# A change to a kernel

A Trainium2 kernel in raw Bass. Each change is traced through the code before it is run; then its result is given, and at the end why.

## The inputs

From the reference program:

~~~python
D_MODEL = 2048
BATCH = 1
SEQ = 256
DEPTH = 2
GRID_W = 64
EPS = 1e-6
ATT_HEADS = 8
ATT_KV_HEADS = 2
ATT_HEAD_DIM = D_MODEL // 16
ROPE_THETA = 10000.0
Q_BLOCK = 128
ML_HEADS = 4
ML_HEAD_DIM = D_MODEL // 8
ML_CHUNK = 128
CONV_W = 5
POOL_WINDOWS = (2, 4, 8, 16)
POOL_GROUPS = 4
POOL_DIM = D_MODEL // POOL_GROUPS
PEER_HEADS = 8
PEER_NKEYS = 128
PEER_EXPERTS = PEER_NKEYS * PEER_NKEYS
PEER_TOPK = 16
PEER_DKEY = 256
PEER_BLOCK = 128
N_EVEN = (DEPTH + 1) // 2
N_ODD = DEPTH // 2
ATT_Q = ATT_HEADS * ATT_HEAD_DIM
ATT_KV = ATT_KV_HEADS * ATT_HEAD_DIM
ML_W = ML_HEADS * ML_HEAD_DIM
N_GATE_COLS = 4 * ML_HEADS
MIX_W = ATT_Q + ML_W
IN_SPLITS = [ATT_Q, ATT_Q + ATT_KV, ATT_Q + 2 * ATT_KV, ATT_Q + 2 * ATT_KV + 2 * ML_W,
             ATT_Q + 2 * ATT_KV + 3 * ML_W, ATT_Q + 2 * ATT_KV + 4 * ML_W]
IN_WIDTH = ATT_Q + 2 * ATT_KV + 4 * ML_W + N_GATE_COLS
kernel_name = 'hybrid_gqa_mlstm_pool_peer_encoder'
_drawn_inputs = setup_inputs
def setup_inputs(seed: int = 0) -> dict:
    key = jax.random.key(seed)
    ks = jax.random.split(key, 20)
    f32 = jnp.float32
    nrm = lambda k, shape, scale: jax.random.normal(k, shape, f32) * scale
    gain = lambda k, shape: 1.0 + 0.02 * jax.random.normal(k, shape, f32)
    f_bias = jnp.linspace(3.0, 6.0, ML_HEADS, dtype=f32)
    zeros_h = jnp.zeros((ML_HEADS,), f32)
    gate_base = jnp.concatenate([zeros_h, f_bias, zeros_h, f_bias])
    return {
        'x': nrm(ks[0], (BATCH, SEQ, D_MODEL), 1.0),
        'norm_mix_g': gain(ks[1], (DEPTH, D_MODEL)),
        'norm_ffn_g': gain(ks[2], (DEPTH, D_MODEL)),
        'w_in': nrm(ks[3], (N_EVEN, D_MODEL, IN_WIDTH), D_MODEL ** -0.5),
        'b_gate': gate_base[None, :] + nrm(ks[4], (N_EVEN, N_GATE_COLS), 0.1),
        'conv_w': nrm(ks[5], (N_EVEN, CONV_W, 2 * ML_W), CONV_W ** -0.5),
        'q_gain': gain(ks[6], (N_EVEN, ATT_HEAD_DIM)),
        'k_gain': gain(ks[7], (N_EVEN, ATT_HEAD_DIM)),
        'ml_gain': gain(ks[8], (N_EVEN, ML_W)),
        'w_out': nrm(ks[9], (N_EVEN, MIX_W, D_MODEL), MIX_W ** -0.5),
        'pool_w': nrm(ks[10], (N_ODD, POOL_GROUPS, POOL_DIM, POOL_DIM), POOL_DIM ** -0.5),
        'layer_scale': gain(ks[11], (N_ODD, D_MODEL)),
        'peer_wq': nrm(ks[12], (DEPTH, D_MODEL, PEER_HEADS * PEER_DKEY), D_MODEL ** -0.5),
        'peer_keys': nrm(ks[13], (DEPTH, PEER_HEADS, 2, PEER_NKEYS, PEER_DKEY // 2), (PEER_DKEY // 2) ** -0.5),
        'peer_u': nrm(ks[14], (DEPTH, PEER_EXPERTS, D_MODEL), D_MODEL ** -0.5),
        'peer_v': nrm(ks[15], (DEPTH, PEER_EXPERTS, D_MODEL), PEER_HEADS ** -0.5),
        'norm_f': gain(ks[16], (D_MODEL,)),
    }
def setup_inputs(seed=0):
    import zlib
    import numpy as np
    out = dict(_drawn_inputs(seed))
    spreads = {}
    factors = {'q_gain': 4.66,
     'k_gain': 4.803,
     'layer_scale': 26.133,
     'norm_f': 24.415,
     'ml_gain': 10.47,
     'norm_ffn_g': 2.932}
    for name, (base, spread) in spreads.items():
        noise = np.random.default_rng([zlib.crc32(name.encode()), seed]).standard_normal(out[name].shape)
        drawn = base * np.exp(spread * noise) if base else spread * noise
        out[name] = __import__('jax').numpy.asarray(drawn.astype(out[name].dtype))
    for name, factor in factors.items():
        out[name] = (out[name] * factor).astype(out[name].dtype)
    return out
~~~

## The kernel

This version passes the check below. Parts that the changes do not touch are left out, as marked.

~~~python
import math
from contextlib import ExitStack
import concourse.bass as bass
from concourse import mybir
fp32 = mybir.dt.float32
u32 = mybir.dt.uint32
ALU = mybir.AluOpType
ACT = mybir.ActivationFunctionType
X = mybir.AxisListType.X
P = 128
D = 2048
TB = 2
S = TB * P
KC = D // P
LAYERS = 2
EPS = 1e-6
AH, AKV, AD = 8, 2, 128
# ... lines 18 to 20 left out
PH, PK, NK = 8, 16, 128
EXPERTS = NK * NK
NEG = -3.0e38
BANK = 512
R_AK = 0
# ... lines 26 to 34 left out
NO = D // BANK
MC = MD // P
HALF = KC // 2
WR = 3
UT0, UT1, UP = 6, 7, 3
VD, VG = 1024, D - 1024
VH = VD // 2
VR, DR = 8, 4
POOLW = (2, 4, 8, 16)
HK = PH * PK
BAND = (0, P - max(POOLW) // 2)
LAST_T0 = 16
# ... lines 47 to 50 left out
QT = 4
QUADS = P // QT
W_AT, V_AT, VD_AT, T_AT = 8192, 0, 4096, 40960
# ... lines 54 to 60 stand in the diff
            return ctx.enter_context(nc.sbuf_tensor(name, shape, dt))
        h = sb("h", [P, TB, D])
        xnT = sb("xnT", [P, KC, S])
        gB = sb("gB", [P, D])
        cst = sb("cst", [P, 9 * P])
        ident, tri_f, tri_b, ones = (cst[:, i * P:(i + 1) * P] for i in range(4))
        masks = cst[:, 4 * P:6 * P].rearrange("p (d r) -> p d r", d=2)
        rope_c = cst[:, 6 * P:7 * P].rearrange("p (t a f) -> p t a f", t=TB, a=2)
# ... lines 69 to 79 stand in the diff
        psum += [ctx.enter_context(nc.psum_tensor(f"bank{i}", [P, BANK], fp32)) for i in range(4, 8)]
        def carver(at, end):
            place = [at]
# ... lines 83 to 98 left out
        wqb = carver(W_AT + 2 * KC * P * 2, ARENA)(2, KC, 2 * P)
# ... lines 100 to 117 left out
        def ring(at, n):
            return [arena[:, at + i * D:at + (i + 1) * D] for i in range(n)]
        U = [ring(0, UT0), ring(W_AT + P * P, 2) + [fifth] + ring(0, 4)]
        UX = ring(UT0 * D, 2) + [gB[:, :]]
        UXT = [a.rearrange("p (c n) -> p c n", c=KC) for a in ring(OUT_AT + D, 2)]
        sT = carver(T_AT, ARENA)(3, P)
        wq_slots = [wqb[:, 0], wqb[:, 1]]
        xns = [xn0, xn1]
        place = [P]
        def spare(*shape):
            n = math.prod(shape)
            v = cst[:, place[0]:place[0] + n]
            place[0] += n
            assert place[0] <= 8 * P
            names = "abcd"[:len(shape)]
            return v if len(shape) == 1 else v.rearrange(
                f"p ({' '.join(names)}) -> p {' '.join(names)}", **{c: d for c, d in zip(names[:-1], shape[:-1])})
        gates = spare(GROUPS, PK)
        act = spare(TB, HK)
        diag = act.rearrange("p t (b n) -> p (t b) n", b=1)
# ... lines 138 to 143 stand in the diff
        vdense = carver(VD_AT, W_AT)(DR, VD)
        goh1 = gB[:, 0:2 * QT * P].rearrange("p (b i n) -> p b i n", b=2, i=QT)
        goh2 = gB[:, 2 * QT * P:4 * QT * P].rearrange("p (b i n) -> p b i n", b=2, i=QT)
        poolw = carver(W_AT, ARENA)(4, 4, BANK)
        carve = carver(OUT_AT + D, T_AT)
        PM = carve(4, TB, S)
        lsB = carve(D)
        ytmp = eq.rearrange("p q k a -> p (q k a)").rearrange("p (a b) -> p a b", a=2)
        idx_all = sb("idx_all", [P, GROUPS, PK], u32)
        i16 = sb("i16", [P, 4, PK], u32)
        pos = sb("pos", [P, TB, PK], u32)
        ab = sb("ab", [P, TB, 2, PK], u32)
        yT = carver(W_AT, ARENA)(KC, S)
        nrm0 = yT.rearrange("p a b -> p (a b)").rearrange("p (t d) -> p t d", t=TB)
        wslot = [carver(a, ARENA)(HALF, BANK) for a in (W_AT + KC * S, OUT_AT, OUT_AT + HALF * BANK)]
        raw = carver(0, W_AT)(TB, RAW)
        carve = carver(2 * W_AT, OUT_AT)
        mqkT = carve(2 * MH * MC, S + 2 * PAD)
        cv = carve(2, S)
# ... lines 163 to 182 left out
        aT = carve(AKV + AH, S)
        Pb = carve(2, S)
        PT = carve(2, 2, P)
        carve = carver(at, OUT_AT)
        kw = carve(TB, MH, MD)
        Csb = carve(2, MC, MD + 1)
        Isb = carve(2, MD + 1)
# ... lines 190 to 198 stand in the diff
            q_sq q_ms q_root rope_done atp_mm atp_ready sc_mm nmax p_exp p_ready pt_mm pt_ready pv_mm yt_ready
            s_mm a_ready at_mm at_ready c_mm c_ready i_mm i_ready n_mm comb_done
            y_sq y_ms y_root mo_sig hm_ready ymt_mm ymt_ready part_done part_added out_mm h_ready
            q_mm q_ready sc_done sc_free bd_ready ex_done idx_ready
            xp_ready ux_tp ux_ev ux_mm picked dot_done gelu_done w_ready st_mm st_ready hot_act hot_dve spread_mm spread_ev diag_ready diag_mm
            vd_used vacc_done dense_done acc_evac
            pool_mm pool_act pool_dve py_mm h1_ready fin_ready
# ... lines 206 to 208 left out
        ld_wq = [s["ld_wq0"], s["ld_wq1"]]
# ... lines 210 to 220 left out
        vd_got = [ctx.enter_context(nc.semaphore(f"vd_got{i}")) for i in range(DR)]
        gathered = [(0, hk) for hk in range(ND)]
        for i in range(HK - ND):
# ... lines 224 to 229 stand in the diff
            return r if r < 2 else r + 2
        class Steps:
            def __init__(self):
                self.n = 0
            def link(self, eng, ins):
                self.n += 1
                ins.then_inc(s["dve"], 1)
                eng.wait_ge(s["dve"], self.n)
# ... lines 238 to 243 left out
        LAST_HALF = 2 * N_IN + 2 * NO - 1 + WR
        def half_read(i):
            c, m = i // 2, i - 2 * N_IN
            if m >= NO:
                return s["out_mm"], m - NO + 1
# ... lines 249 to 257 left out
        def _(sp):
            def load_half(i, src):
                if i >= WR:
# ... lines 261 to 268 stand in the diff
                sp.dma_start(wq_slots[slot].rearrange("p k c -> p (k c)"), wq[L, hd]).then_inc(ld_wq[slot], 16)
            sp.dma_start(h[:, 0, :], x[0:P, :]).then_inc(s["ld_x0"], 16)
            gain(0)
            sp.dma_start(cst[:], consts).then_inc(s["ld_c"], 16)
            sp.dma_start(h[:, 1, :], x[P:S, :]).then_inc(s["ld_x1"], 16)
            for i in range(2):
                load_half(i, w_proj[i // 2, i % 2])
            sp.dma_start(wg, w_gates.rearrange("p (k c) -> p k c", k=KC)).then_inc(s["ld_small"], 16)
            sp.dma_start(bgB, b_gate.partition_broadcast(P)).then_inc(s["ld_small"], 16)
            sp.dma_start(cvw, conv_w).then_inc(s["ld_small"], 16)
            sp.dma_start(gB_q, q_gain.partition_broadcast(P)).then_inc(s["ld_small"], 16)
            sp.dma_start(gB_k, k_gain.partition_broadcast(P)).then_inc(s["ld_small"], 16)
            sp.dma_start(mlg, ml_gain.partition_broadcast(P)).then_inc(s["ld_small"], 16)
            for i in range(2, 2 * N_IN):
                load_half(i, w_proj[i // 2, i % 2])
                if i == 4:
                    gain(1)
            for m in range(2 * NO):
                load_half(2 * N_IN + m, w_out[m])
                if m == NO + 1:
                    sp.wait_ge(s["ymt_ready"], 2 * TB)
                    sp.wait_ge(s["yt_ready"], AU)
                    sp.dma_start(keysT, keys[0].rearrange("p (a n) -> p a n", a=2 * PH)).then_inc(s["ld_keys"], 16)
                    for hd in range(2):
                        load_wq(0, hd)
            sp.wait_ge(s["out_mm"], NO + 1)
# ... lines 295 to 302 stand in the diff
                    sp.wait_ge(s["dot_done"], (L + 1) * NDOT)
                sp.dma_start(vdense[:, n % DR], pvd[L][n]).then_inc(vd_got[n % DR], 16)
            for L in range(LAYERS):
                for hd in range(2, PH):
                    sp.wait_ge(s["q_mm"], EVENTS * L + hd + 1)
                    load_wq(L, hd)
                for n in range(NK):
# ... lines 310 to 326 stand in the diff
                    cols = slice(c * D // 2, (c + 1) * D // 2)
                    sp.dma_start(out[t * P:(t + 1) * P, cols], h[:, t, cols]).then_inc(s["out_done"], 16)
            sp.wait_ge(s["out_done"], 16 * 2 * TB)
        @block.gpsimd
        def _(pool):
            def row(n):
                return idx_all[:, n // PK, n % PK:n % PK + 1]
            def gather_u(L, n):
                if n % PK == 0:
                    pool.wait_ge(s["idx_ready"], ROUTES * (L + 1) if n // HK else ROUTES * L + n // PK + 1)
                if on_pe(n):
                    i = turns.index(n)
                    if i >= UP:
                        pool.wait_ge(s["ux_tp"], 4 * (L * NUX + i - UP + 1))
                    elif i == 2:
                        pool.wait_ge(s["xn_ready"], 4 * L + 4)
                    elif L:
                        pool.wait_ge(s["py_mm"], 8)
                    else:
                        pool.wait_ge(s["out_mm"], TB * NO)
# ... lines 347 to 351 left out
                if t == 0:
                    if d >= UT0:
                        pool.wait_ge(s["dot_done"], L * NDOT + d - UT0 + 1)
                    elif L == 0:
                        pool.wait_ge(s["out_mm"], TB * NO if d >= 4 else 1)
# ... lines 357 to 369 left out
            def gather_v(L, m):
                t, hk = gathered[m]
                if m >= VR + ND:
                    pool.wait_ge(s["vacc_done"], L * NV + m - VR - ND + 1)
# ... lines 374 to 386 left out
                    gather_u(L, n)
                for m in range(ROWS):
                    gather_v(L, m)
# ... lines 390 to 417 stand in the diff
                    activation(xnT[:, 4 * q:4 * q + 4, t * P:(t + 1) * P],
                               psum[turn_bank(o, t) + q][:, :].rearrange("p (a b) -> p a b", a=4), ACT.Copy
                               ).then_inc(s["xt_act"], 1)
            def evac_raw(r):
                for t in range(TB):
                    e.wait_ge(s["raw_done"], TB * r + t + 1)
                    activation(raw[:, t, r * BANK:(r + 1) * BANK], psum[4 + t][:, :], ACT.Copy
                               ).then_inc(s["raw_evac"], 1)
            e.wait_ge(s["one_set"], 1)
            for t in range(TB):
                norm(0, t)
# ... lines 429 to 433 left out
            activation(elog, eabs, ACT.Exp, scale=-1.0).then_inc(s["elog_done"], 1)
# ... lines 435 to 445 left out
            for t in range(TB):
                for i in range(AKV + AH):
                    if t + i:
                        e.wait_ge(s["q_sq"], (AKV + AH) * t + i)
                    activation(sqt[:, 0:AD], raw[:, t, R_AK + i * AD:R_AK + (i + 1) * AD], ACT.Square,
                               accum_out=sq1[:, t, i:i + 1]).then_inc(s["q_sq"], 1)
            e.wait_ge(s["q_ms"], 1)
            activation(sq1, sq1, ACT.Sqrt).then_inc(s["q_root"], 1)
            def silu(c):
                e.wait_ge(s["conv_done"], c + 1)
                activation(mqkT[:, c, PAD:PAD + S], cv[:, c % 2], ACT.Silu).then_inc(s["silu_done"], 1)
            def attention(i):
                if i < AU:
# ... lines 459 to 461 left out
                    activation(Pb[:, i % 2], psum[SC_BANK[i % 2]][:, 0:S], ACT.Exp,
                               bias=nmx[:, i % 2:i % 2 + 1], scale=AD ** -0.5,
                               accum_out=psm[:, i % 2:i % 2 + 1]).then_inc(s["p_exp"], 1)
                if 1 <= i <= AU:
# ... lines 466 to 469 left out
                    activation(PT[:, u % 2], psum[1][:, 0:S].rearrange("p (a b) -> p a b", a=2),
                               ACT.Copy).then_inc(s["pt_ready"], 1)
# ... lines 472 to 477 left out
            for g in range(8 * N_MQK):
# ... lines 479 to 488 left out
                if hf == 1:
                    e.wait_ge(s["mqk_done"], 4 * n + i + 1)
                    activation(mqkT[:, 4 * n + i, PAD:PAD + S], psum[4 + i][:, 0:S], ACT.Copy).then_inc(s["mqk_evac"], 1)
# ... lines 492 to 500 left out
            for t in range(TB):
                for hp in range(2):
                    e.wait_ge(s["ktp_done"], 2 * t + hp + 1)
                    for i in range(2):
                        hd = 2 * hp + i
                        activation(kw[:, t, hd], psum[6 + hp][:, i * MD:(i + 1) * MD], ACT.Copy,
                                   scale=expo[:, 32 + 4 * t + hd:33 + 4 * t + hd]).then_inc(s["kw_ready"], 1)
            evac_raw(N_QKV + 1)
            def mlstm(i):
                if i < MU:
                    for c in range(MC):
# ... lines 512 to 514 left out
                        activation(Csb[:, i % 2, c], psum[2 + c][:, 0:MD + 1], ACT.Copy).then_inc(s["c_ready"], 1)
                if i:
# ... lines 517 to 521 left out
                    activation(AT[:, u % 2], psum[1][:, 0:2 * P].rearrange("p (a b) -> p a b", a=2),
                               ACT.Copy).then_inc(s["at_ready"], 1)
# ... lines 524 to 527 left out
                    activation(Isb[:, u % 2], psum[2][:, 0:MD + 1], ACT.Copy,
                               scale=expo[:, w:w + 1]).then_inc(s["i_ready"], 1)
# ... lines 530 to 537 left out
            for t in range(TB):
                for hd in range(MH):
                    e.wait_ge(*((s["y_sq"], MH * t + hd) if t + hd else (s["q_sq"], TB * (AKV + AH))))
                    activation(sqt, hm[:, t, hd], ACT.Square, accum_out=sq2[:, t, hd:hd + 1]).then_inc(s["y_sq"], 1)
            e.wait_ge(s["y_ms"], 1)
            activation(sq2, sq2, ACT.Sqrt).then_inc(s["y_root"], 1)
# ... lines 544 to 568 left out
            def stage_xn(L, t):
                e.wait_ge(s["xn_ready"], 2 + 4 * L + t + 1)
                if t:
                    e.wait_ge(s["dot_done"], L * NDOT + ND0)
                else:
                    e.wait_ge(s["xt_act"], 4 * (2 + L))
                    e.wait_ge(s["xt_dve"], 4 * (2 + L))
                for n in range(4):
                    activation(psum[n][:, :], xns[t][:, n * BANK:(n + 1) * BANK], ACT.Copy).then_inc(s["xp_ready"], 1)
            def turn_u(L, i):
                if i >= 2:
                    e.wait_ge(s["ux_mm"], L * NUX + i - 1)
                for b in range(4):
                    e.wait_ge(s["ux_tp"], 4 * (L * NUX + i) + b + 1)
                    activation(UXT[i % 2][:, 4 * b:4 * b + 4], psum[4][:, :].rearrange("p (a b) -> p a b", a=4),
                               ACT.Copy).then_inc(s["ux_ev"], 1)
# ... lines 585 to 589 left out
            def turned(L, t):
                e.wait_ge(s["st_mm"], TB * L + t + 1)
                activation(sT, psum[6][:, 0:3 * P].rearrange("p (a b) -> p a b", a=3), ACT.Copy).then_inc(s["st_ready"], 1)
            def one_hots(L, q):
# ... lines 594 to 599 left out
                for x, oh in enumerate((oh1, oh2)):
                    for i in range(QT):
                        t = QT * q + i
                        ins = activation(oh[:, b, i], iota, ACT.Square, scale=-1.0, bias=sT[:, x, t:t + 1])
                    marks.append(mark(ins))
                for x, oh in enumerate((oh1, oh2)):
                    e.wait_ge(s["act"], marks[x])
                    flat = oh[:, b].rearrange("p i n -> p (i n)")
                    ins = activation(flat, flat, ACT.Relu, scale=-1.0, bias=1.0)
                e.wait_ge(s["act"], mark(ins))
                for i in range(QT):
                    t = QT * q + i
                    ins = activation(oh2[:, b, i], oh2[:, b, i], ACT.Copy, scale=sT[:, 2, t:t + 1])
                ins.then_inc(s["hot_act"], 1)
            def diagonal(L, i):
                if i >= DG:
                    e.wait_ge(s["diag_mm"], L * ND + i - DG + 1)
                activation(diag[:, i % DG], ident, ACT.Copy, scale=wv[:, 0, i:i + 1]).then_inc(s["diag_ready"], 1)
            def spread_out(L, t, q):
                e.wait_ge(s["spread_mm"], QUADS * (TB * L + t) + q + 1)
                activation(W[t][:, QT * q:QT * q + QT], psum[4 + q % 2][:, :].rearrange("p (a b) -> p a b", a=QT), ACT.Copy
# ... lines 621 to 630 stand in the diff
                route_exp(L, 0, 0, 1)
                if L:
                    norm(1 + 2 * L, 1)
                    route_q(L, 1, 0, 1)
                else:
                    route_q(L, 1, 0, 1)
                    norm(1 + 2 * L, 1)
# ... lines 638 to 660 left out
                gelu(L, 1)
                turned(L, 1)
                for q in range(QUADS):
# ... lines 664 to 689 stand in the diff
                    vec.scalar_tensor_tensor(dst[:, cols], h[:, t, cols], rs[:, tt], gB[:, cols], ALU.mult, ALU.mult
                                             ).then_inc(s["fin_ready" if o == 4 else "xn_ready"], 1)
            def evac_xt(o, t):
                for q in (1, 3):
                    v.wait_ge(s["tp_done"], 8 * o + 4 * t + q + 1)
                    vec.tensor_copy(xnT[:, 4 * q:4 * q + 4, t * P:(t + 1) * P],
                                    psum[turn_bank(o, t) + q][:, :].rearrange("p (a b) -> p a b", a=4)).then_inc(s["xt_dve"], 1)
            vec.memset(one, 1.0).then_inc(s["one_set"], 1)
            vec.memset(mqkT[:, :, 0:PAD], 0.0)
            link(vec.memset(mqkT[:, :, PAD + S:], 0.0))
            for t in range(TB):
                norm(0, t)
            for t in range(TB):
                evac_xt(0, t)
            v.wait_ge(s["ld_small"], 6 * 16)
            v.wait_ge(s["gates_mm"], 1)
            g_ps = psum[6][:, 0:TB * 4 * MH].rearrange("p (t c) -> p t c", t=TB)
            vec.tensor_tensor(gsb.rearrange("p t d x m -> p t (d x m)"), g_ps,
                              bgB.unsqueeze(1).to_broadcast([P, TB, 4 * MH]), ALU.add).then_inc(s["gsum"], 1)
# ... lines 709 to 751 left out
            vec.tensor_scalar(sq1, sq1, 1.0 / AD, EPS, ALU.mult, ALU.add).then_inc(s["q_ms"], 1)
            v.wait_ge(s["q_root"], 1)
            link(vec.reciprocal(sq1, sq1))
            for t in range(TB):
                for i in range(AKV + AH):
                    hv = raw[:, t, R_AK + i * AD:R_AK + (i + 1) * AD]
# ... lines 758 to 760 left out
            def rotate(t):
                n = AKV + AH
                src = raw[:, t, R_AK:R_AK + n * AD].rearrange("p (n a x f) -> p n a x f", n=n, a=2, x=2)
                dst = qkr.rearrange("p (n a x f) -> p n a x f", n=n, a=2, x=2)
# ... lines 765 to 825 left out
            vec.tensor_scalar(kk, kk, MD ** -0.5, None, ALU.mult).then_inc(s["kscaled"], 1)
            v.wait_ge(s["em_ready"], 1)
            for i in range(MU + 1):
                if i < MU:
# ... lines 830 to 833 left out
                    vec.tensor_tensor(A[:, i % 2], psum[0][:, 0:P].unsqueeze(1).to_broadcast([P, 2, P]),
                                      Em[:, t, :, hd], ALU.mult).then_inc(s["a_ready"], 1)
# ... lines 836 to 856 left out
            vec.tensor_scalar(sq2, sq2, 1.0 / MD, EPS, ALU.mult, ALU.add).then_inc(s["y_ms"], 1)
# ... lines 858 to 865 left out
            for t in range(TB):
                hf_ = hm[:, t].rearrange("p m c -> p (m c)")
                vec.tensor_tensor(hf_, hf_, raw[:, t, R_MO:RAW], ALU.mult).then_inc(s["hm_ready"], 1)
            for n in range(NO):
                v.wait_ge(s["part_done"], n + 1)
                hv = h[:, 1, n * BANK:(n + 1) * BANK]
                vec.tensor_tensor(hv, psum[4 + n][:, :], hv, ALU.add).then_inc(s["part_added"], 1)
            def add_mixer(t):
                if t:
                    v.wait_ge(s["part_added"], NO)
                for i in range(NO):
                    n = NO - 1 - i if t else i
                    v.wait_ge(s["out_mm"], NO * t + i + 1)
                    hv = h[:, t, n * BANK:(n + 1) * BANK]
                    vec.tensor_tensor(hv, psum[n][:, :], hv, ALU.add).then_inc(s["h_ready"], 1)
# ... lines 881 to 933 left out
            def route_experts(L, r, t0, t1):
# ... lines 935 to 952 left out
                vec.scalar_tensor_tensor(of_route(idx_all[:, :, :].rearrange("p (t g) k -> p t g k", t=TB), r, tsl),
                                         i1, float(NK), i2, ALU.mult, ALU.add).then_inc(s["idx_ready"], 1)
# ... lines 955 to 962 left out
            def dot(L, n):
# ... lines 964 to 972 left out
                vec.tensor_tensor_reduce(out=u, in0=u, in1=low[:, :] if staged else xns[t], scale=1.0, scalar=0.0, op0=ALU.mult, op1=ALU.add,
                                         accum_out=act[:, t, hk:hk + 1]).then_inc(s["dot_done"], 1)
            def pick(L, i):
# ... lines 976 to 979 left out
                vec.tensor_tensor_reduce(out=picked[:, i % 4], in0=psum[5][:, i % 4 * P:(i % 4 + 1) * P], in1=ident, scale=1.0, scalar=0.0,
                                         op0=ALU.mult, op1=ALU.add, accum_out=act[:, 0, n:n + 1]).then_inc(s["picked"], 1)
# ... lines 982 to 985 left out
            def add_v(L, j):
# ... lines 987 to 989 left out
                if j >= 2:
                    v.wait_ge(s["vacc_done"], L * NV + (j if gathered[m - 1][0] == t else j - 1))
                acc = h[:, t, VD:D]
                vec.scalar_tensor_tensor(acc, vslots[m % VR], wv[:, t, hk:hk + 1], acc, ALU.mult, ALU.add
                                         ).then_inc(s["vacc_done"], 1)
            def add_diagonals(L):
                v.wait_ge(s["diag_mm"], (L + 1) * ND)
                for c in range(2):
                    hv = h[:, 0, VD + c * VG // 2:VD + (c + 1) * VG // 2]
                    ins = vec.tensor_tensor(hv, psum[6 + c][:, 0:VG // 2], hv, ALU.add)
                link(ins)
            def one_hots(L, q):
# ... lines 1002 to 1006 left out
                ts = slice(QT * q, QT * q + QT)
                vec.tensor_tensor(goh1[:, b], iota.unsqueeze(1).to_broadcast([P, QT, P]),
                                  sT[:, 0, ts].unsqueeze(2).to_broadcast([P, QT, P]), ALU.is_equal)
                for i in range(QT):
# ... lines 1011 to 1022 stand in the diff
                    cols = slice(g * BANK, (g + 1) * BANK)
                    link(vec.tensor_tensor(ytmp[:, g % 2], psum[g][:, :], lsB[:, cols], ALU.mult))
                    vec.tensor_tensor(h[:, t, cols], h[:, t, cols], ytmp[:, g % 2], ALU.add).then_inc(s["h1_ready"], 1)
# ... lines 1026 to 1035 stand in the diff
                norm(1 + 2 * L, 0)
                evac_xt(1 + L, 0)
                route_halves(L, 0, 0, 1)
# ... lines 1039 to 1074 left out
                        if j == PH and k == 5:
                            weigh(L, 0)
                weigh(L, 1)
# ... lines 1078 to 1092 stand in the diff
            tr = nc.tensor.transpose
            def transpose_xn(o, norm_o, t, src):
                pe.wait_ge(s["xn_ready"], TB * norm_o + t + 1)
                for q in range(4):
                    if 4 * o + 2 * t:
                        pe.wait_ge(s["xt_act" if q % 2 == 0 else "xt_dve"], 4 * o + 2 * t)
                    for i in range(4):
                        k = 4 * q + i
                        ins = tr(psum[turn_bank(o, t) + q][:, i * P:(i + 1) * P], src[:, k * P:(k + 1) * P], ident)
                    ins.then_inc(s["tp_done"], 1)
            def straight_half(i, r, hf, middle=None, after=None):
                slot, got = w_half(i)
                pe.wait_ge(w_got[slot], got)
                for t in range(TB):
                    if hf == 0 and r:
                        pe.wait_ge(s["raw_evac"], TB * (r - 1) + t + 1)
                    for k in range(HALF):
                        ins = mm(psum[4 + t][:, :], xnT[:, HALF * hf + k, t * P:(t + 1) * P], wslot[slot][:, k],
# ... lines 1111 to 1119 left out
            pe.wait_ge(s["ld_c"], 16)
            for t in range(TB):
                transpose_xn(0, 0, t, nrm0[:, t])
            pe.wait_ge(s["xt_act"], 4)
            pe.wait_ge(s["xt_dve"], 4)
            straight_half(0, 0, 0)
            pe.wait_ge(s["ld_small"], 6 * 16)
# ... lines 1127 to 1223 left out
            def mlstm(i):
                if i < MU:
# ... lines 1226 to 1235 left out
                    for c in range(MC):
# ... lines 1237 to 1240 left out
                        mm(psum[2 + c][:, MD:MD + 1], kwc, ones[:, 0:1], start=True, stop=True).then_inc(s["c_mm"], 1)
# ... lines 1242 to 1337 left out
            def project_pooled(t, g):
                if t:
                    pe.wait_ge(s["h1_ready"], g + 1)
                else:
                    pe.wait_ge(s["pool_act"], g + 1)
                    pe.wait_ge(s["pool_dve"], g + 1)
# ... lines 1344 to 1365 left out
            def turn(L, t):
                pe.wait_ge(s["w_ready"], TB * L + t + 1)
                pe.wait_ge(s["q_ready"], EVENTS * (L + 1))
                for i, src in enumerate((i12[:, t, 0].rearrange("p g k -> p (g k)"),
                                         i12[:, t, 1].rearrange("p g k -> p (g k)"), wv[:, t])):
                    ins = tr(psum[6][:, i * P:(i + 1) * P], src, ident)
                ins.then_inc(s["st_mm"], 1)
            def spread(L, t, q):
# ... lines 1374 to 1378 left out
                for i in range(QT):
                    ins = mm(psum[4 + q % 2][:, i * P:(i + 1) * P], o1[:, q % 2, i], o2[:, q % 2, i], start=True, stop=True)
                ins.then_inc(s["spread_mm"], 1)
            def diagonal(L, i):
                pe.wait_ge(v_got[i % VR], L * 16 * ROWS // VR + landed(i, VR))
                pe.wait_ge(s["diag_ready"], L * ND + i + 1)
                for c in range(2):
                    ins = mm(psum[6 + c][:, 0:VG // 2], diag[:, i % DG], vslots[i % VR][:, c * VG // 2:(c + 1) * VG // 2],
# ... lines 1387 to 1413 stand in the diff
                transpose_xn(1 + L, 1 + 2 * L, 0, xn0)
                pe.wait_ge(s["ld_keys"], 16 * (L + 1))
                pe.wait_ge(s["xt_act"], 4 * (1 + L) + 2)
                pe.wait_ge(s["xt_dve"], 4 * (1 + L) + 2)
# ... lines 1418 to 1431 left out
                pe.wait_ge(s["xt_act"], 4 * (2 + L))
                pe.wait_ge(s["xt_dve"], 4 * (2 + L))
# ... lines 1434 to 1476 left out
def kernel(**inputs):
# ... lines 1478 to 1481 left out
    def tiles(w, halves):
        n = w.shape[1] // BANK
        return w.reshape(halves, KC // halves, P, n, BANK).transpose(3, 0, 2, 1, 4).reshape(n, halves, P, -1)
    def by_second_key(v):
        return v.reshape(NK, NK, D)[:, :, :VD].transpose(1, 0, 2)
# ... lines 1487 to 1490 left out
    cols = [w_in[:, aq:ak], w_in[:, :aq], w_in[:, ak:av], w_in[:, av:mq], w_in[:, mq:mv], w_in[:, mv:mo]]
    w_proj = np.concatenate(cols, 1)
    consts, poolm = _constants(np)
    arrays = {
# ... lines 1495 to 1498 left out
        "w_gates": w_in[:, mo:].reshape(KC, P, 4 * MH).transpose(1, 0, 2).reshape(P, -1),
        "w_out": tiles(a["w_out"][0], 2).transpose(1, 0, 2, 3).reshape(2 * NO, P, -1),
        "b_gate": a["b_gate"][0],
        "conv_w": a["conv_w"][0].reshape(CW, 4 * MH, P).transpose(2, 1, 0).reshape(P, -1),
        "q_gain": a["q_gain"][0],
# ... lines 1504 to 1509 stand in the diff
        "keys": a["peer_keys"].reshape(LAYERS, 2 * PH, NK, P).transpose(0, 3, 1, 2).reshape(LAYERS, P, -1),
        "pu0": a["peer_u"][0], "pvg0": a["peer_v"][0][:, VD:], "pvd0": by_second_key(a["peer_v"][0]),
        "pu1": a["peer_u"][1], "pvg1": a["peer_v"][1][:, VD:], "pvd1": by_second_key(a["peer_v"][1]),
# ... lines 1513 to 1519 left out
    args.append(nc.dram_tensor("out", (S, D), fp32, kind="ExternalOutput").ap())
    hybrid_encoder(nc, *args)
    r = run_bass_kernel_spmd(nc, [arrays], core_ids=[0])
    return r.results[0]["out"].reshape(1, S, D)
~~~

## The check

Each version is built for the chip and then run in the instruction-level simulator with its race detector on. The run must end, and the outputs must be finite and agree with the reference within bounds. A version can fail by a data race, a semaphore race, a deadlock, NaN or inf, wrong values, a read of memory that it has not written, or a refusal by the build. The simulator fills memory that was never written with NaN and refuses most reads of bytes that still belong to an earlier tile.

## Change 1, to the kernel above

~~~diff
--- before.py
+++ after.py
@@ -54,7 +54,7 @@
 ARENA = 41344
 OUT_AT = 33152
 def hybrid_encoder(nc, x, consts, poolm, w_proj, w_gates, w_out, b_gate, conv_w, q_gain, k_gain,
-                   ml_gain, gains, layer_scale, pool_w, wq, keys, pu0, pvg0, pvd0, pu1, pvg1, pvd1, out):
+                   ml_gain, gains, pool_gain, layer_scale, pool_w, wq, keys, pu0, pvg0, pvd0, pu1, pvg1, pvd1, out):
     pu, pvg, pvd = [pu0, pu1], [pvg0, pvg1], [pvd0, pvd1]
     with ExitStack() as ctx:
         def sb(name, shape, dt=fp32):
@@ -69,11 +69,10 @@
         rope_s = cst[:, 7 * P:8 * P].rearrange("p (t a f) -> p t a f", t=TB, a=2)
         iota = cst[:, 8 * P:9 * P]
         iota16 = iota[:, 0:PK]
-        stat = sb("stat", [P, 14])
+        stat = sb("stat", [P, 16])
         ss, ms, rt, rs = (stat[:, 2 * i:2 * i + 2] for i in range(4))
-        ROOT_LOADS = ((0, 0), (2, 1), (4, 1))
-        one, root_load = stat[:, 8:9], stat[:, 9:9 + len(ROOT_LOADS)]
-        ss_half, ms_half = stat[:, 12:13], stat[:, 13:14]
+        one, root_load = stat[:, 8:9], stat[:, 9:12]
+        ss_dense, ms_dense = stat[:, 12:14], stat[:, 14:16]
         arena = sb("arena", [P, ARENA])
         low = ctx.enter_context(nc.psum_tensor("low", [P, 4 * BANK], fp32))
         psum = [low[:, i * BANK:(i + 1) * BANK] for i in range(4)]
@@ -138,6 +137,7 @@
         wv = spare(TB, HK)
         b16, bd, ex = spare(TB, PK), spare(TB, PK), spare(TB, PK)
         exs, exr = spare(TB), spare(TB)
+        gT = spare(KC)
         xnT_flat = xnT[:, :, :].rearrange("p k s -> p (k s)")
         vslots = [xnT_flat[:, i * VG:(i + 1) * VG] for i in range(4)]
         vslots += [arena[:, V_AT + i * VG:V_AT + (i + 1) * VG] for i in range(VR - 4)]
@@ -190,9 +190,9 @@
         num2 = carve(MD + 1)
         A = carve(2, 2, P)
         AT = carve(2, 2, P)
-        names = """ld_x0 ld_x1 ld_c ld_small ld_gain ld_keys ld_wq0 ld_wq1 ld_pool ld_pm ld_scale out_done
+        names = """ld_x0 ld_x1 ld_c ld_small ld_gain ld_keys ld_wq0 ld_wq1 ld_pool ld_pm ld_pg ld_scale out_done
             w_got0 w_got1 w_got2 w_used
-            one_set sq_half sq_done ms_done root_done xn_ready tp_done xt_act xt_dve
+            one_set sq_dense sq_done ms_done root_done xn_ready tp_done xt_act xt_dve
             gates_mm gsum eabs_done elog_done ln_done lf_ready cum_done scol_ready srow_done
             expi_ready expo_done em_sub em_ready
             raw_done raw_evac mqk_done mqk_evac conv_done silu_done kscaled ktp_done kw_ready
@@ -224,6 +224,8 @@
             gathered += [(1, i), (0, ND + i)]
         gathered += [(1, hk) for hk in range(HK - ND, HK)]
         NV = len(gathered) - ND
+        def pace(n):
+            return (NV - 3) * (n - 2) // NK - (NK - n) // 4
         def landed(m, ring):
             return 16 * (m // ring + 1)
         def pe_event(r):
@@ -261,8 +263,8 @@
                     sp.wait_ge(*half_read(i - WR))
                 sp.dma_start(wslot[i % WR].rearrange("p k c -> p (k c)"), src).then_inc(w_got[i % WR], 16)
             def gain(o):
-                if o:
-                    sp.wait_ge(s["xn_ready"], TB * o)
+                if o == 1:
+                    sp.wait_ge(s["xn_ready"], TB)
                 sp.dma_start(gB[:], gains[o].partition_broadcast(P)).then_inc(s["ld_gain"], 16)
             def load_wq(L, hd):
                 slot = hd % 2
@@ -295,8 +297,8 @@
             slot, _ = w_half(LAST_HALF)
             sp.dma_start(wslot[slot].rearrange("p k c -> p (k c)"), w_out[NO]).then_inc(w_got[slot], 16)
             def load_vd(L, n):
-                if n > 8:
-                    sp.wait_ge(s["vacc_done"], L * NV + (NV - 8) * (n - 3) // NK)
+                if pace(n) > 0:
+                    sp.wait_ge(s["vacc_done"], L * NV + pace(n))
                 if n >= DR:
                     sp.wait_ge(s["vd_used"], L * (NK - 1) + n - DR + 1)
                 else:
@@ -310,17 +312,20 @@
                     load_vd(L, n)
                     if n == 16:
                         sp.wait_ge(s["spread_mm"], TB * QUADS * (L + 1))
-                        gain(2 + 2 * L)
+                        gain(3 + L)
                 if L == 0:
                     sp.wait_ge(s["dense_done"], 1)
                     sp.dma_start(PM.rearrange("p g t s -> p (g t s)"), poolm).then_inc(s["ld_pm"], 16)
+                    sp.dma_start(gT, pool_gain).then_inc(s["ld_pg"], 16)
                     sp.wait_ge(s["vacc_done"], NV - 2)
-                    sp.dma_start(poolw, pool_w.rearrange("p (g k c) -> p g k c", g=4, k=4)).then_inc(s["ld_pool"], 16)
-                    sp.dma_start(lsB, layer_scale.partition_broadcast(P)).then_inc(s["ld_scale"], 16)
+                    for g in range(4):
+                        sp.dma_start(poolw[:, g].rearrange("p k c -> p (k c)"), pool_w[:, g * D:(g + 1) * D]
+                                     ).then_inc(s["ld_pool"], 16)
+                        if g == 0:
+                            sp.dma_start(lsB, layer_scale.partition_broadcast(P)).then_inc(s["ld_scale"], 16)
                     load_wq(1, 0)
                     sp.dma_start(keysT, keys[1].rearrange("p (a n) -> p a n", a=2 * PH)).then_inc(s["ld_keys"], 16)
                     load_wq(1, 1)
-                    gain(3)
             for t in range(TB):
                 for c in range(2):
                     sp.wait_ge(s["fin_ready"], 2 * t + c + 1)
@@ -390,28 +395,31 @@
         @block.scalar
         def _(e):
             activation = nc.scalar.activation
+            def square_gathered(o, t):
+                e.wait_ge(s["vacc_done"], NV * (o // 2) - LAST_T0 * (1 - t))
+                activation(xns[0][:, t * VG:(t + 1) * VG], h[:, t, VD:D], ACT.Square, accum_out=ss[:, t:t + 1]).then_inc(s["sq_done"], 1)
+            def add_dense(o, t):
+                e.wait_ge(s["dense_done"], o // 2)
+                for c in range(2):
+                    activation(h[:, t, c * VH:(c + 1) * VH], psum[2 * t + c][:, 0:VH], ACT.Copy).then_inc(s["acc_evac"], 1)
+                e.wait_ge(s["acc_evac"], NO * (o // 2 - 1) + 2 * t + 2)
+                activation(xns[1][:, t * VD:(t + 1) * VD], h[:, t, 0:VD], ACT.Square, accum_out=ss_dense[:, t:t + 1]
+                           ).then_inc(s["sq_dense"], 1)
             def norm(o, t):
                 dst = nrm0[:, t] if o == 0 else xns[t]
-                if (o, t) in ROOT_LOADS:
-                    i = ROOT_LOADS.index((o, t))
-                    activation(root_load[:, i:i + 1], one, ACT.Sqrt)
                 if o == 0:
+                    if t == 0:
+                        activation(root_load[:, 0:1], one, ACT.Sqrt)
                     e.wait_ge(s["ld_x1" if t else "ld_x0"], 16)
                 elif o == 1:
                     e.wait_ge(s["h_ready"], NO * (t + 1))
                 elif o == 3:
                     e.wait_ge(s["h1_ready"], 4 * (t + 1))
                     e.wait_ge(s["pool_mm"], KC // 2)
-                else:
-                    e.wait_ge(s["acc_evac"], NO * (o // 2 - 1) + 2 * t + 2)
-                    e.wait_ge(s["vacc_done"], NV * (o // 2) - LAST_T0 * (1 - t))
-                cols = slice(VD if t and o in (2, 4) else 0, D)
-                activation(dst[:, cols], h[:, t, cols], ACT.Square, accum_out=ss[:, t:t + 1]).then_inc(s["sq_done"], 1)
+                if o in (0, 1, 3):
+                    activation(dst, h[:, t, :], ACT.Square, accum_out=ss[:, t:t + 1]).then_inc(s["sq_done"], 1)
                 e.wait_ge(s["ms_done"], TB * o + t + 1)
                 activation(rt[:, t:t + 1], ms[:, t:t + 1], ACT.Sqrt).then_inc(s["root_done"], 1)
-            def square_dense(o):
-                e.wait_ge(s["acc_evac"], NO * (o // 2))
-                activation(xns[1][:, 0:VD], h[:, 1, 0:VD], ACT.Square, accum_out=ss_half).then_inc(s["sq_half"], 1)
             def evac_xt(o, t):
                 for q in (0, 2):
                     e.wait_ge(s["tp_done"], 8 * o + 4 * t + q + 1)
@@ -621,10 +629,13 @@
                            ).then_inc(s["spread_ev"], 1)
             for L in range(LAYERS):
                 if L:
+                    e.wait_ge(s["ld_pg"], 16)
                     for n in range(0, KC // 2, 2):
                         e.wait_ge(s["pool_mm"], n + 1)
-                        activation(xnT[:, 2 * n:2 * n + 2], psum[n][:, :].rearrange("p (a b) -> p a b", a=2), ACT.Copy
-                                   ).then_inc(s["pool_act"], 1)
+                        for i in range(2):
+                            c = 2 * n + i
+                            ins = activation(xnT[:, c], psum[n][:, i * S:(i + 1) * S], ACT.Copy, scale=gT[:, c:c + 1])
+                        ins.then_inc(s["pool_act"], 1)
                 norm(1 + 2 * L, 0)
                 evac_xt(1 + L, 0)
                 route_q(L, 0, 0, 1)
@@ -664,26 +675,44 @@
                     if q % (QUADS // ND) == 0:
                         diagonal(L, q // (QUADS // ND))
                     spread_out(L, 1, q)
-                norm(2 + 2 * L, 0)
-                square_dense(2 + 2 * L)
-                norm(2 + 2 * L, 1)
+                o = 2 + 2 * L
+                activation(root_load[:, 1 + L:2 + L], one, ACT.Sqrt)
+                add_dense(o, 0)
+                square_gathered(o, 0)
+                norm(o, 0)
+                add_dense(o, 1)
+                square_gathered(o, 1)
+                norm(o, 1)
         @block.vector
         def _(v):
             st = Steps()
             vec = nc.vector
             def link(ins):
                 st.link(v, ins)
-            def norm(o, t):
+            def mean_square(o, t):
                 tt = slice(t, t + 1)
                 v.wait_ge(s["sq_done"], TB * o + t + 1)
-                if t and o in (2, 4):
-                    ins = vec.scalar_tensor_tensor(ms[:, tt], ss[:, tt], 1.0 / D, ms_half, ALU.mult, ALU.add)
+                if o in (2, 4):
+                    v.wait_ge(s["sq_dense"], TB * (o // 2 - 1) + t + 1)
+                    link(vec.tensor_scalar(ms_dense[:, tt], ss_dense[:, tt], 1.0 / D, EPS, ALU.mult, ALU.add))
+                    ins = vec.scalar_tensor_tensor(ms[:, tt], ss[:, tt], 1.0 / D, ms_dense[:, tt], ALU.mult, ALU.add)
                 else:
                     ins = vec.tensor_scalar(ms[:, tt], ss[:, tt], 1.0 / D, EPS, ALU.mult, ALU.add)
                 ins.then_inc(s["ms_done"], 1)
+            def scale_pooling(t):
+                v.wait_ge(s["root_done"], TB * 2 + t + 1)
+                link(vec.reciprocal(rs[:, t:t + 1], rt[:, t:t + 1]))
+                if t == 0:
+                    v.wait_ge(s["ld_pm"], 16)
+                rows = PM[:, :, t, BAND[t]:S]
+                vec.tensor_scalar(rows, rows, rs[:, t:t + 1], None, ALU.mult).then_inc(s["xn_ready"], 1)
+            def norm(o, t):
+                tt = slice(t, t + 1)
+                if o in (0, 1, 3):
+                    mean_square(o, t)
                 v.wait_ge(s["root_done"], TB * o + t + 1)
                 link(vec.reciprocal(rs[:, tt], rt[:, tt]))
-                v.wait_ge(s["ld_gain"], 16 * (o + 1))
+                v.wait_ge(s["ld_gain"], 16 * (o if o > 2 else o + 1))
                 dst = nrm0[:, t] if o == 0 else h[:, t, :] if o == 4 else xns[t]
                 for c in range(2) if o == 4 else range(1):
                     cols = slice(c * D // 2, (c + 1) * D // 2) if o == 4 else slice(0, D)
@@ -1011,12 +1040,6 @@
                     t = QT * q + i
                     ins = vec.tensor_scalar(goh2[:, b, i], iota, sT[:, 1, t:t + 1], sT[:, 2, t:t + 1], ALU.is_equal, ALU.mult)
                 ins.then_inc(s["hot_dve"], 1)
-            def add_dense(L):
-                v.wait_ge(s["dense_done"], L + 1)
-                for t in range(TB):
-                    for c in range(2):
-                        hv = h[:, t, c * VH:(c + 1) * VH]
-                        vec.tensor_tensor(hv, psum[2 * t + c][:, 0:VH], hv, ALU.add).then_inc(s["acc_evac"], 1)
             def add_pooled(t):
                 for g in range(4):
                     v.wait_ge(s["py_mm"], 4 * t + g + 1)
@@ -1026,10 +1049,13 @@
             add_mixer(0)
             for L in range(LAYERS):
                 if L:
+                    v.wait_ge(s["ld_pg"], 16)
                     for n in range(1, KC // 2, 2):
                         v.wait_ge(s["pool_mm"], n + 1)
-                        vec.tensor_copy(xnT[:, 2 * n:2 * n + 2], psum[n][:, :].rearrange("p (a b) -> p a b", a=2)
-                                        ).then_inc(s["pool_dve"], 1)
+                        for i in range(2):
+                            c = 2 * n + i
+                            ins = vec.tensor_scalar(xnT[:, c], psum[n][:, i * S:(i + 1) * S], gT[:, c:c + 1], None, ALU.mult)
+                        ins.then_inc(s["pool_dve"], 1)
                     v.wait_ge(s["ld_scale"], 16)
                     add_pooled(0)
                     v.wait_ge(s["h1_ready"], 4)
@@ -1078,15 +1104,20 @@
                 for q in range(QUADS):
                     one_hots(L, q)
                 add_diagonals(L)
+                o = 2 + 2 * L
                 for j in range(NV):
                     add_v(L, j)
-                    if j == NV - 10:
-                        add_dense(L)
-                    if j == NV - 6:
-                        norm(2 + 2 * L, 0)
-                        v.wait_ge(s["sq_half"], L + 1)
-                        link(vec.tensor_scalar(ms_half, ss_half, 1.0 / D, EPS, ALU.mult, ALU.add))
-                norm(2 + 2 * L, 1)
+                    if j == NV - 4:
+                        mean_square(o, 0)
+                    if j == NV - 3 and L == 0:
+                        scale_pooling(0)
+                if L:
+                    norm(o, 0)
+                mean_square(o, 1)
+                if L:
+                    norm(o, 1)
+                else:
+                    scale_pooling(1)
         @block.tensor
         def _(pe):
             mm = nc.tensor.matmul
@@ -1387,27 +1418,30 @@
                              start=i == 0, stop=i == ND - 1)
                 ins.then_inc(s["diag_mm"], 1)
             def dense(L, n):
+                if n == 0:
+                    for t in range(TB):
+                        for c in range(2):
+                            mm(psum[2 * t + c][:, 0:VH], ident, h[:, t, c * VH:(c + 1) * VH], start=True, stop=False)
                 pe.wait_ge(vd_got[n % DR], L * 16 * NK // DR + landed(n, DR))
                 for t in range(TB):
                     for c in range(2):
                         ins = mm(psum[2 * t + c][:, 0:VH], W[t][:, :, n], vdense[:, n % DR, c * VH:(c + 1) * VH],
-                                 start=n == 0, stop=n == NK - 1)
+                                 start=False, stop=n == NK - 1)
                 ins.then_inc(s["dense_done" if n == NK - 1 else "vd_used"], 1)
             for L in range(LAYERS):
                 if L:
-                    pe.wait_ge(s["ld_pm"], 16)
                     pe.wait_ge(s["acc_evac"], 4)
                     for t in range(TB):
                         pe.wait_ge(s["xn_ready"], 4 + t + 1)
                         for n in range(KC // 2):
                             for i in range(2):
                                 c = 2 * n + i
-                                ins = mm(psum[n][:, i * S + BAND[t]:(i + 1) * S], xns[t][:, c * P:(c + 1) * P],
+                                ins = mm(psum[n][:, i * S + BAND[t]:(i + 1) * S], h[:, t, c * P:(c + 1) * P],
                                          PM[:, c // 4, t, BAND[t]:S], start=t == 0 and i == 0, stop=t == 1 and i == 1)
                             if t:
                                 ins.then_inc(s["pool_mm"], 1)
-                    pe.wait_ge(s["ld_pool"], 16)
                     for g in range(4):
+                        pe.wait_ge(s["ld_pool"], 16 * (g + 1))
                         project_pooled(0, g)
                 else:
                     project_mlstm(1, 3)
@@ -1504,6 +1538,7 @@
         "k_gain": a["k_gain"][0],
         "ml_gain": a["ml_gain"][0],
         "gains": np.stack([a["norm_mix_g"][0], a["norm_ffn_g"][0], a["norm_mix_g"][1], a["norm_ffn_g"][1], a["norm_f"]]),
+        "pool_gain": a["norm_mix_g"][1].reshape(KC, P).T,
         "layer_scale": a["layer_scale"][0],
         "pool_w": a["pool_w"][0].reshape(4, 4, P, BANK).transpose(2, 0, 1, 3).reshape(P, -1),
         "wq": a["peer_wq"].reshape(LAYERS, KC, P, PH, 2 * P).transpose(0, 3, 2, 1, 4).reshape(LAYERS, PH, P, -1),
~~~

### Trace

1. The hunks in order.
   - Signature: a `pool_gain` input is added.
   - `stat` grows 14→16 columns; `root_load` is 9:12, `ss_dense` 12:14, `ms_dense` 14:16.
   - `gT = spare(KC)` takes 16 columns of `cst`.
   - Semaphores: `ld_pg` is new, and `sq_half` becomes `sq_dense`.
   - `pace(n)` gates `load_vd`.
   - Gain loads drop from five to four.
   - `poolw` loads in four pieces.
   - Scalar: `square_gathered`, `add_dense`, a new `norm`, and pooling evacuation scaled by `gT`.
   - Vector: `mean_square`, `scale_pooling`, and the old `add_dense` removed.
   - Tensor: `dense` seeds the banks through `ident`, and pooling reads `h`.
   - Host: `pool_gain` array.

2. `stat` width. `ss, ms, rt, rs` fill 0:8, `one` is 8, and the rest are disjoint up to 16. `ROOT_LOADS` disappears; its printed uses all go. `root_load` columns 0, 1, 2 are used at o=0, L=0 and L=1. Closed.

3. `spare` budget. `place` starts at P=128 and may reach 1024, giving 896 columns. GROUPS is left out; `idx_all` is `[P, GROUPS, PK]` with `n // PK`, and n runs over TB·HK = 256 rows, so GROUPS = 16 and `gates` takes 256. `act` takes 2·128 = 256 (HK = 8·16) and `wv` 256. `b16, bd, ex` take 32 each = 96, and `exs, exr` 2 each = 4. The sum is 868; with `gT`'s 16 it is 884 ≤ 896. The assertion holds. These bytes are `cst` columns 128..1023, holding tri, ones, masks and rope, which layer 0 uses first. `gT` sits at columns 996..1011, inside `rope_s` (7P = 896 to 1023). Its DMA follows `dense_done` ≥ 1, long after rope; and `ld_c` wrote the bytes well before. Rope reads by Vector precede Vector's route work, which feeds the dense weights. Closed.

4. Gain counts. SP issues `gain(0)`, `gain(1)`, then at L=0 n=16 `gain(3)`, at L=1 `gain(4)`. Landed totals are 16, 32, 48, 64. Vector waits for `16*(o if o > 2 else o+1)`: o=0→16, 1→32, 3→48, 4→64. They match. Does `gain(3)` overwrite gB while read? gB holds `goh1`, `goh2` and the third slot of UX. The `spread_mm ≥ TB*QUADS*(L+1)` wait covers the one-hots; UX's last use is before `st_mm`, since `turn` waits for the weights. xn_ready is no longer waited for, but the norm's gB read at o=1 precedes the weights. At L=1 does the o=3 gain read precede `gain(4)`? Spread of L=1 depends on it. In layer 1, gathering into `gB` waits `py_mm ≥ 8` or, at i == 2, `xn_ready ≥ 4*L+4` = 8 for L=1.

5. xn_ready counts. o=0 gives 2, o=1 gives 4, the two `scale_pooling` calls give 6, o=3 gives 8; o=4 goes to `fin_ready`. Pooling waits 5 and 6, `transpose_xn(2, 3, 0)` waits 7, and `stage_xn(1, t)` waits 2+4+t+1 = 7, 8. Consistent.

6. Squares. `sq_done`: o=0..4 each add two, in t order. `mean_square` waits TB·o+t+1. For o=2, t=0: 5, after `square_gathered(2,0)`. `ms_done` and `root_done` follow 5, 6. `sq_dense` waits TB·(o//2−1)+t+1: o=2→1, 2; o=4→3, 4. Good.

7. `square_gathered` targets `xns[0][:, t*VG..]`, `add_dense` `xns[1][:, t*VD..]`; VG = VD = 1024, so halves are disjoint. Readers of xns: `dot` products and Scalar's `stage_xn`, ordered through the dense chain. Does `W` or a PE reader of xns remain? The transposes finished before the dense products. xn0/xn1 position is in an unseen line, but the old norm wrote both whole slots at t=0 and t=1 there. At o=2, t=0 the old code wrote `xns[0]` and, through `square_dense`, `xns[1][0:VD]` before t=1; the new `xns[1]` upper half is written after acc_evac. Closed.

8. Deadlock check with vacc. `square_gathered(o,0)` waits `vacc_done ≥ NV*(o//2) − 16`. For L=0, NV−16; Vector passes it while adding. Vector at j=NV−4 has issued NV−3 adds, then waits on `mean_square(o,0)`, which needs Scalar's `add_dense(o,0)`, which needs `dense_done`. Dense needs every vd load. `load_vd` n=127 waits for `pace(127)` = (NV−3)·125//128 − 0, below NV−3. So the last load is satisfiable before Vector blocks. For n=127 (NK−n)//4 = 0; no larger n exists. From m = VR + ND on, gathered v needs only `vacc_done`. In layer 1 bases L·NV add. Then SP after L=0 waits `vacc_done ≥ NV−2`: needs add j=NV−3, issued after `mean_square(o,0)`, which waits for Scalar `norm`'s squares only. At j=NV−3, `scale_pooling(0)` waits `root_done` 5, which follows `ms_done`, then `ld_pm` 16, issued after `dense_done`. All reachable. `square_gathered(o,1)` waits NV·(o//2), and Vector's remaining adds precede `mean_square(o,1)`. Closed. Does `LAST_T0` = 16 mean the last 16 adds belong to t=1? `gathered` ends with (1, hk) for HK−ND..HK−1, i.e. ND entries, so ND must be at least 16; `QUADS // ND` with QUADS=32 fits 16, and the prior code used the same bound. `add_diagonals` precedes the adds with a link.

9. Dense seeding. At n=0, `mm(psum[2t+c][:, 0:VH], ident, h[...], start=True, stop=False)`; VH = 512 = one bank of fp32, so `start` covers the whole bank, and n=0's `start=False` accumulates. In the Trainium skill's PSUM page, first_mm clears the bits, writes and sets them, so accumulation is sound. Is ident (cst 0:128) intact? `spare` starts at P, so yes. Result h + dense = correct; the fp32 identity multiply is exact in the simulator to bounds.

10. Who orders PE's read of `h[:, t, 0:VD]` against its writer? L=0: writer is Vector's `add_mixer`, h_ready; PE has waited on xn_ready (o=1), which depends on Scalar's square after `h_ready ≥ NO*(t+1)`. L=1: `add_pooled` precedes norm(3). Ordered. Are banks 0–3 free before the seed? It runs at `dense(L,0)` before the `vd_got` wait. The previous start write sat after that wait. vd_got n=0 came after SP's `dot_done ≥ (L+1)*NDOT`; `dot` reads `low` (banks 0–3) when staged. So the removed order must come from elsewhere.

11. Does PE hold another wait covering the last dot? `turn(L,1)` waits `w_ready ≥ TB*L+2`, from weights of t=1, built on gelu of `act`, which needs all dots of t=1 (staged dots). `spread(L,...)` needs `st_ready` from `turned`, and the dense step reads `W[1]`, whose `spread_ev` comes after all spreads. Where dense is called is left out, but its n=0 product needs W of both tiles, so it must follow those waits; if the wait for the last W sits before `dense(L,0)`, the seed follows it too. The printed `dense` has no spread wait inside, so it stands at the call site. gelu → weigh follows the last dots, so banks are free. Closed.

12. Scalar `add_dense` writes h from PSUM after `dense_done`, all matmuls done, so PE's reading of h is over. Vector's `add_v` touches VD:D only, disjoint. `acc_evac` is NO=4 per layer; the own-queue wait 4·(o//2−1)+2t+2: 2, 4, then 6, 8. PE at L=1 waits acc_evac ≥ 4. Good. For o=4, `norm` overwrites h[:, 0, :] with the output: it reads rs, gB; Scalar's squares of t=0 are covered by root_done.

13. Pooling reads `h[:, t]` raw and PM scaled by rs per source row; PM's partition is the source token, so sum = pool of normalised rows; gT per output channel partition is equivalent. PM's columns before BAND[1] are unread for t=1. Order of h: xn_ready 5 needs all t=0 squares, but does PE's h t=0 read see the final adds? Squares waited for them. `add_pooled(0)` writes h t=0 after `pool_mm` 8 via Vector's pool waits and py_mm: `pool_mm` increments only in the t=1 sweep; Vector sees odd n up to 8. Ordered. Pooling residual is raw h; good.

14. xnT overwritten at evacuation, with `vslots` in xnT: gathers of L=0 finished before `add_v` ended. PM at OUT_AT+D shares UXT, unused after dense. `poolw` and `ld_pool`: four pieces on one semaphore, waits 16, 32, 48, 64.

15. Can `ld_pool ≥ 16` be met by increments of different pieces? SP's queue page says two DMAs in flight sharing one semaphore can fill the count: the Trainium skill's DMA page warns that "wait ≥ 16·(k+1)" may pass before DMA k has landed. PE's waits 16, 32, 48 are partial while all four pieces are in flight with no wait between them. `ld_gain` never does this: each load after the first waits on a consumer. `ld_small` is waited only at its full 96. `ld_wq`, `w_got` and `vd_got` are split per slot, evidently for this reason. So PE may read `poolw[:, 0]` while bytes are unlanded, on a count supplied partly by piece 1. No line between the pieces waits.

16. Forecast. Counts, space and accumulation close; the four-way `ld_pool` wait is open on every schedule, since the pieces are issued with no wait between them. A detector of waits that different increments can meet should name it.

Verdict before the run: it fails with a semaphore race (chance of passing: 14 in 100).

### Result

The version failed with a semaphore race.

~~~text
SemaphoreRace: PE (I-16281) waits for semaphore $108 ld_pool >= 16, which can be met by SP (I-512) (incremented it to 16) and also by SP (I-516) (incremented it to 64): on hardware the wait may pass after either.
~~~

## Trying a fix

Step 15 found it. PE's `ld_pool` >= 16 is meant for piece 0 alone. I-512's increment to 16 can meet it, and so can I-516's, the one to 64. Each piece of `poolw` needs its own semaphore, which keeps the loads split and in flight together.

~~~diff
--- before.py
+++ after.py
@@ -191,5 +191,5 @@
         A = carve(2, 2, P)
         AT = carve(2, 2, P)
-        names = """ld_x0 ld_x1 ld_c ld_small ld_gain ld_keys ld_wq0 ld_wq1 ld_pool ld_pm ld_pg ld_scale out_done
+        names = """ld_x0 ld_x1 ld_c ld_small ld_gain ld_keys ld_wq0 ld_wq1 ld_pool0 ld_pool1 ld_pool2 ld_pool3 ld_pm ld_pg ld_scale out_done
             w_got0 w_got1 w_got2 w_used
             one_set sq_dense sq_done ms_done root_done xn_ready tp_done xt_act xt_dve
@@ -321,5 +321,5 @@
                     for g in range(4):
                         sp.dma_start(poolw[:, g].rearrange("p k c -> p (k c)"), pool_w[:, g * D:(g + 1) * D]
-                                     ).then_inc(s["ld_pool"], 16)
+                                     ).then_inc(s[f"ld_pool{g}"], 16)
                         if g == 0:
                             sp.dma_start(lsB, layer_scale.partition_broadcast(P)).then_inc(s["ld_scale"], 16)
@@ -1442,5 +1442,5 @@
                                 ins.then_inc(s["pool_mm"], 1)
                     for g in range(4):
-                        pe.wait_ge(s["ld_pool"], 16 * (g + 1))
+                        pe.wait_ge(s[f"ld_pool{g}"], 16)
                         project_pooled(0, g)
                 else:
~~~

Each new semaphore receives one increment of 16 in the whole run, and PE waits for exactly that before product `g`, so no other piece can meet the wait. Three semaphores are added. The names are likely made into semaphores by splitting the string. The main remaining risk is a second fault that the first hid, in the bank seeding or the reuse of `h` and `xns`. Chance of passing: 84 in 100.

The patched version passed the check.

The run confirms that one semaphore per piece clears the race and that no second fault shows in this check; the patched version was not run on a chip. The patch cures the fault: the four loads stay in flight together, and PE still starts on `poolw[:, 0]` without waiting for the rest. Nothing of the change is given up. How `names` becomes semaphores was a guess at left-out lines, marked as likely.

## Why change 1 failed

Before the change one `poolw` load brought `ld_pool` to 16, so PE's single wait for 16 counted the full total.

The rule is on the Trainium skill's DMA page: the engines of a DMA finish independently, and loads in flight on one semaphore can fill each other's count. Of the four waits only 64 was certain; 32 and 48 had the same gap as 16.

A chip would be exposed too: the page reports stale reads seen on trn2 with this pattern. This kernel on a chip is not run.

The trace in hindsight. The forecast was right, and step 15 decided it. Some side remarks are false. Step 7 says "the old norm wrote both whole slots at t=0 and t=1", but at o=2 and 4 Scalar's old `norm` wrote only columns `VD` to `D` of `xns[1]` at t=1; `square_dense` wrote the rest. Step 4 names `py_mm ≥ 8` as a wait for gathering into `gB`, but `gB` is the third slot of `UX`, and the printed `py_mm` branch is reached only at i = 0 and 1. Step 8 speaks of `norm`'s squares, but at o=2 the squares come from `add_dense` and `square_gathered`. Step 8's ND and step 11's call site of `dense` and gelu chain rest on left-out lines. The patched version passed with the seeding, `pace` and pooling changes unaltered, which settles those doubts for this check only.

To carry over. When one DMA is split into several that are consumed piece by piece, check that each partial wait has a semaphore of its own, or that every increment it does not count is ordered after the wait or after the increments it counts; on a shared one, with the loads in flight together, only the full total shows that a given piece has landed.
